# A change to a kernel

A Trainium2 kernel in Tile. Each change is traced through the code before it is run; then its result is given, and at the end why.

## The reference

~~~python
import jax, jax.numpy as jnp
from jax import lax
import numpy as np
D_MODEL = 1024
BATCH = 1
SEQ = 1024
DEPTH = 2
CHUNK = 64
N_A_LAYERS = DEPTH // 2
N_B_LAYERS = DEPTH - N_A_LAYERS
GMLP_BLOCK = 128
GMLP_WIDTH = D_MODEL
GMLP_GROUPS = 8
GMLP_GROUP_DIM = GMLP_WIDTH // GMLP_GROUPS
N_HEADS = 16
HEAD_DIM = D_MODEL // N_HEADS
LEFT_CHUNKS = 8
BAND = (LEFT_CHUNKS + 1) * CHUNK
PAD = LEFT_CHUNKS * CHUNK
REL_CLIP = 128
REL_SIZE = 2 * REL_CLIP + 1
D_FF = ((8 * D_MODEL // 3 + 127) // 128) * 128
CONV_WIDTH = 3
EPS = 1e-6
NEG_INF = -1e30
kernel_name = "hybrid_gmlp_chunkattn_yoco_convffn"
def rmsnorm(x, g):
    xf = x.astype(jnp.float32)
    y = xf * lax.rsqrt(jnp.mean(xf * xf, axis=-1, keepdims=True) + EPS)
    return (y * g.astype(jnp.float32)).astype(x.dtype)
def gmlp_mixer(h, w_in, v_norm_g, w_s, b_s, w_out):
    B, S, _ = h.shape
    z = jax.nn.gelu(h @ w_in)
    u, v = jnp.split(z, 2, axis=-1)
    v = rmsnorm(v, v_norm_g)
    pos_chunk = jnp.arange(GMLP_BLOCK) // CHUNK
    mask = pos_chunk[:, None] >= pos_chunk[None, :]
    w = jnp.where(mask[None], w_s, 0)
    v = v.reshape(B, S // GMLP_BLOCK, GMLP_BLOCK, GMLP_GROUPS, GMLP_GROUP_DIM)
    s = jnp.einsum('gij,bnjgc->bnigc', w, v) + b_s.T[None, None, :, :, None]
    out = u * s.reshape(B, S, GMLP_WIDTH)
    return out @ w_out
def chunk_attention(h, k, v, w_q, rel_bias, w_o):
    B, S, _ = h.shape
    nc = S // CHUNK
    scale = HEAD_DIM ** -0.5
    q = (h @ w_q).reshape(B, nc, CHUNK, N_HEADS, HEAD_DIM) * scale
    qc = jnp.moveaxis(q, 1, 0)
    kp = jnp.pad(k, ((0, 0), (PAD, 0), (0, 0), (0, 0)))
    vp = jnp.pad(v, ((0, 0), (PAD, 0), (0, 0), (0, 0)))
    qi = jnp.arange(CHUNK)[:, None]
    kj = jnp.arange(BAND)[None, :]
    rel_idx = jnp.clip(qi - kj + PAD, -REL_CLIP, REL_CLIP) + REL_CLIP
    bias = rel_bias[:, rel_idx].astype(jnp.float32)
    def one_chunk(args):
        c, qb = args
        start = c * CHUNK
        kb = lax.dynamic_slice_in_dim(kp, start, BAND, axis=1)
        vb = lax.dynamic_slice_in_dim(vp, start, BAND, axis=1)
        sc = jnp.einsum('bqhd,bkhd->bhqk', qb, kb).astype(jnp.float32) + bias
        valid = (start - PAD + jnp.arange(BAND)) >= 0
        sc = jnp.where(valid[None, None, None, :], sc, NEG_INF)
        p = jax.nn.softmax(sc, axis=-1).astype(vb.dtype)
        return jnp.einsum('bhqk,bkhd->bqhd', p, vb)
    o = lax.map(one_chunk, (jnp.arange(nc), qc))
    o = jnp.moveaxis(o, 0, 1).reshape(B, S, N_HEADS * HEAD_DIM)
    return o @ w_o
def conv_ffn(h, w_in, conv_w, conv_b, w_down):
    a = h @ w_in
    C = a.shape[-1]
    a = lax.conv_general_dilated(
        a, conv_w[:, None, :].astype(a.dtype), window_strides=(1,),
        padding=[(CONV_WIDTH - 1, 0)], dimension_numbers=('NWC', 'WIO', 'NWC'),
        feature_group_count=C) + conv_b
    up, gate = jnp.split(a, 2, axis=-1)
    return (jax.nn.silu(gate) * up) @ w_down
def setup_inputs(seed: int = 0) -> dict:
    key = jax.random.key(seed)
    ks = jax.random.split(key, 20)
    nrm = lambda k, shape, s: jax.random.normal(k, shape, jnp.float32) * s
    gain = lambda k, shape: 1.0 + nrm(k, shape, 0.02)
    HD = N_HEADS * HEAD_DIM
    return {
        "x": nrm(ks[0], (BATCH, SEQ, D_MODEL), 1.0),
        "a_norm_g": gain(ks[1], (N_A_LAYERS, D_MODEL)),
        "a_w_in": nrm(ks[2], (N_A_LAYERS, D_MODEL, 2 * GMLP_WIDTH), D_MODEL ** -0.5),
        "a_v_norm_g": gain(ks[3], (N_A_LAYERS, GMLP_WIDTH)),
        "a_w_s": nrm(ks[4], (N_A_LAYERS, GMLP_GROUPS, GMLP_BLOCK, GMLP_BLOCK), GMLP_BLOCK ** -0.5),
        "a_b_s": 1.0 + nrm(ks[5], (N_A_LAYERS, GMLP_GROUPS, GMLP_BLOCK), 0.01),
        "a_w_out": nrm(ks[6], (N_A_LAYERS, GMLP_WIDTH, D_MODEL), GMLP_WIDTH ** -0.5),
        "kv_norm_g": gain(ks[7], (D_MODEL,)),
        "w_kv": nrm(ks[8], (D_MODEL, 2 * HD), D_MODEL ** -0.5),
        "b_norm_g": gain(ks[9], (N_B_LAYERS, D_MODEL)),
        "b_w_q": nrm(ks[10], (N_B_LAYERS, D_MODEL, HD), D_MODEL ** -0.5),
        "b_rel_bias": nrm(ks[11], (N_B_LAYERS, N_HEADS, REL_SIZE), 0.5),
        "b_w_o": nrm(ks[12], (N_B_LAYERS, HD, D_MODEL), HD ** -0.5),
        "f_norm_g": gain(ks[13], (DEPTH, D_MODEL)),
        "f_w_in": nrm(ks[14], (DEPTH, D_MODEL, 2 * D_FF), D_MODEL ** -0.5),
        "f_conv_w": nrm(ks[15], (DEPTH, CONV_WIDTH, 2 * D_FF), CONV_WIDTH ** -0.5),
        "f_conv_b": nrm(ks[16], (DEPTH, 2 * D_FF), 0.01),
        "f_w_down": nrm(ks[17], (DEPTH, D_FF, D_MODEL), D_FF ** -0.5),
        "final_norm_g": gain(ks[18], (D_MODEL,)),
    }
def reference(x, a_norm_g, a_w_in, a_v_norm_g, a_w_s, a_b_s, a_w_out,
              kv_norm_g, w_kv, b_norm_g, b_w_q, b_rel_bias, b_w_o,
              f_norm_g, f_w_in, f_conv_w, f_conv_b, f_w_down, final_norm_g):
    B, S, _ = x.shape
    h = x
    k_shared = v_shared = None
    for l in range(DEPTH):
        if l < N_A_LAYERS:
            h = h + gmlp_mixer(rmsnorm(h, a_norm_g[l]), a_w_in[l], a_v_norm_g[l],
                               a_w_s[l], a_b_s[l], a_w_out[l])
        else:
            if l == N_A_LAYERS:
                kv = rmsnorm(h, kv_norm_g) @ w_kv
                k_shared, v_shared = jnp.split(kv, 2, axis=-1)
                k_shared = k_shared.reshape(B, S, N_HEADS, HEAD_DIM)
                v_shared = v_shared.reshape(B, S, N_HEADS, HEAD_DIM)
            j = l - N_A_LAYERS
            h = h + chunk_attention(rmsnorm(h, b_norm_g[j]), k_shared, v_shared,
                                    b_w_q[j], b_rel_bias[j], b_w_o[j])
        h = h + conv_ffn(rmsnorm(h, f_norm_g[l]), f_w_in[l], f_conv_w[l],
                         f_conv_b[l], f_w_down[l])
    return rmsnorm(h, final_norm_g)
_drawn_inputs = setup_inputs
def setup_inputs(seed=0):
    import zlib
    import numpy as np
    out = dict(_drawn_inputs(seed))
    spreads = {}
    factors = {'a_norm_g': 2.825,
     'a_v_norm_g': 6.2,
     'a_b_s': 8.0,
     'kv_norm_g': 8.0,
     'b_norm_g': 8.0,
     'f_norm_g': 3.267,
     'f_conv_b': 6.822,
     'final_norm_g': 8.412,
     'b_rel_bias': 3.492}
    for name, (base, spread) in spreads.items():
        noise = np.random.default_rng([zlib.crc32(name.encode()), seed]).standard_normal(out[name].shape)
        drawn = base * np.exp(spread * noise) if base else spread * noise
        out[name] = __import__('jax').numpy.asarray(drawn.astype(out[name].dtype))
    for name, factor in factors.items():
        out[name] = (out[name] * factor).astype(out[name].dtype)
    return out
~~~

## The kernel

This version passes the check below. Parts that the changes do not touch are left out, as marked.

~~~python
from contextlib import ExitStack
from itertools import chain, cycle
import numpy as np
import concourse.bass as bass
import concourse.tile as tile
from concourse import mybir
from concourse._compat import with_exitstack
F32 = mybir.dt.float32
F32R = mybir.dt.float32r
AF = mybir.ActivationFunctionType
ALU = mybir.AluOpType
AX = mybir.AxisListType
PSUM = bass.MemoryType.PSUM
DRAM = bass.MemoryType.DRAM
P = 128
T = 1024
D = 1024
H = 512
KD = D // P
NB = T // P
FF = 2816
# ... lines 22 to 28 stand in the diff
C_AG, C_VG, C_KVG, C_BG, C_FG = 0, 8, 16, 24, 32
C_CW = 48
C_CB = C_CW + 2 * 3 * 2 * NF
C_B256 = C_CB + 2 * 2 * NF
C_N = C_B256 + NH
def f32(ap):
    return ap.bitcast(F32)
@with_exitstack
def trunk(ctx: ExitStack, tc: tile.TileContext, x, a_win, a_wv, a_wst, a_bs, a_wout, w_kv, w_q, w_o,
          f_win, f_wdown, bias, cst, consts, fgain, out):
    nc = tc.nc
    V, S, G = nc.vector, nc.scalar, nc.gpsimd
    ctx.enter_context(tc.manual_schedule(engines={mybir.EngineType.PE}))
    clock, pending, inside = [0.0], [], [False]
    behind = {}
# ... lines 44 to 51 left out
    def put_off(us, fn):
        pending.append((clock[0] + us, len(pending), fn))
        pending.sort(key=lambda e: e[0])
# ... lines 55 to 57 left out
    cp = ctx.enter_context(tc.tile_pool(name="cp", bufs=1))
    yp = ctx.enter_context(tc.tile_pool(name="yp", bufs=16))
    wp = ctx.enter_context(tc.tile_pool(name="wp", bufs=4))
    dp = ctx.enter_context(tc.tile_pool(name="dp", bufs=1, space=DRAM))
    psum = {}
    def open_psum(n, bufs, small=4):
# ... lines 64 to 66 left out
    def open_small(bufs=4):
# ... lines 68 to 90 left out
    cc = cp.tile([P, C_N], F32, name="cc")
# ... lines 92 to 100 left out
    def col(c):
        return cc[:, c:c + 1]
    def split(hi, lo, src, eng=V):
        behind[S] = S.copy(hi, src)
        return eng.tensor_tensor(lo, src, f32(hi), op=ALU.subtract)
# ... lines 106 to 112 left out
    def load_w(src, gain=None, pool=None, new=None, lo=None, raw=None, at=None):
# ... lines 114 to 125 left out
        return tuple(Halves(t) for t in zip(*ws))
    def proj(ps, w, xs):
        for _ in products(ps, w, xs, range(KD), KD - 1):
            pass
    def products(ps, w, xs, ks, last, first=0):
# ... lines 131 to 145 left out
    halves = [slice(0, H), slice(H, T)]
# ... lines 147 to 150 left out
        behind[G] = G.tensor_tensor(r[:, :n], v[:, :n], mhalf[:, :n], op=ALU.pow)
        return r
    def spread(r, pool, eng=None):
# ... lines 154 to 170 left out
    def square_sum(acc, h, m, pool, cs=slice(0, H), apart=False, eng=(2,)):
        if m < 2:
            acc.append(pool.tile([P, H], F32, tag="acc", name="acc", bufs=accs[0]))
# ... lines 174 to 178 left out
        if m == KD - 1 and apart:
            acc.append(sq)
            return
        a = acc[0 if m == KD - 1 else m % 2][:, cs]
        (G if m in eng else V).tensor_tensor(a, a, sq, op=ALU.add)
        if m == KD - 2 and not (apart and cs.start):
            V.tensor_tensor(a, a, acc[1][:, cs], op=ALU.add)
    def rstd_rows(acc, pool, then, cs=slice(0, H)):
        pt = psS("pm")
        sums = [acc[0][:, cs], *([acc[1][:, cs]] if len(acc) > 2 and cs.start else []), *acc[2:]]
        n = (cs.stop - cs.start) // P
        for k, a in enumerate(sums):
            for i in range(n):
                nc.tensor.matmul(pt[:, i:i + 1], a[:, i * P:(i + 1) * P], ones[:, 0:1], start=k == i == 0,
                                 stop=k == len(sums) - 1, skip_group_check=True)
# ... lines 194 to 206 left out
    def norm(h, acc, t, X):
        def scale(r):
            bc = spread(r, npl, S)
            def tile_k(k):
                y = h[k][:, halves[t]]
                V.tensor_tensor(y, y, bc, op=ALU.mult)
                X[f"B{1 + k // 4}{1 + t}"][k % 4] = b = new_y()
                split(*b, y, V if k % 2 else G)
            def sums(k):
                (y11, y12), (y21, y22) = [[h[i][:, hs] for hs in halves] for i in (k, k + 4)]
                V.tensor_tensor(y11, y12, y11, op=ALU.subtract)
                V.tensor_tensor(y12, y22, y12, op=ALU.subtract)
                V.tensor_tensor(y22, y22, y11, op=ALU.subtract)
                G.tensor_tensor(y21, y21, y22, op=ALU.subtract)
            for i in range(KD):
# ... lines 222 to 228 stand in the diff
    tpool, late = {}, []
    def new_x():
        return {n: [None] * 4 for n in ("B12", *RIGHT.values())}
    def new_t():
        return tuple(tpool["p"].tile([P, H], F32R, tag=n, name=n) for n in ("th", "tl"))
    def norm_first(h, acc, gain, X, waits=(4.0, 6.0), lo=None):
        def scale(r):
            bc = spread(r, npl)
            def tile_k(k):
                y = h[k][:, halves[0]]
                V.scalar_tensor_tensor(y, y, col(gain + k), bc, op0=ALU.mult, op1=ALU.mult)
                X["B21" if k >= 4 else "B11"][k % 4] = b = new_y()
                split(*b, y, lo or (V if k % 2 else G))
            for k in range(KD):
                put_off(0.9 * k, lambda k=k: tile_k(k))
        put_off(waits[0], lambda: rstd_rows(acc, npl, lambda r: put_off(waits[1], lambda: scale(r))))
    def norm_second(h, acc, gain, X, wait=3.6):
        def scale(r):
            bc = spread(r, npl, S)
            def ys_of(k):
                return [[h[i][:, hs] for hs in halves] for i in (k, k + 4)]
            def part(n, k, new, y, eng=V):
                X[n][k] = b = new()
                split(*b, y, eng)
            def row(work, parts):
                for k, fn in enumerate(work):
                    fn(k)
# ... lines 256 to 258 left out
            def scaled(k):
                y = h[k][:, halves[1]]
                V.scalar_tensor_tensor(y, y, col(gain + k), bc, op0=ALU.mult, op1=ALU.mult)
            def t1(k):
                (y11, y12), _ = ys_of(k)
                V.tensor_tensor(y11, y12, y11, op=ALU.subtract)
            def t2(k):
# ... lines 266 to 268 left out
                (V if k == 3 else G).tensor_tensor(y21, y21, y22, op=ALU.subtract)
# ... lines 270 to 276 left out
        put_off(wait, lambda: rstd_rows(acc, npl, lambda r: put_off(3.2, lambda: scale(r))))
# ... lines 278 to 289 left out
    def block_sum(A, n, new, eng):
        if n not in A:
            a, b, op = {"S1": ("A21", "A22", ALU.add), "S2": ("S1", "A11", ALU.subtract),
                        "S3": ("A11", "A21", ALU.subtract), "S4": ("A12", "S2", ALU.subtract)}[n]
            a, b = block_sum(A, a, new, eng), block_sum(A, b, new, eng)
            A[n] = new()
            eng.tensor_tensor(A[n], a, b, op=op)
        return A[n]
# ... lines 298 to 300 left out
    npl = npool_ctx.enter_context(tc.tile_pool(name="npl", bufs=3, side="right", reuse_waits="tile"))
    h_all, h = new_h(hp)
    hsave = [dp.tile([KD, P, T], F32, name=f"hsave{i}") for i in range(3)]
# ... lines 304 to 308 left out
    X = new_x()
# ... lines 310 to 319 left out
    rs, rb, vr = [None] * 2, [None] * 2, [None] * 2
    vs = [[h_all[c, t] for c in range(2)] for t in range(2)]
    class Half:
# ... lines 323 to 329 left out
        def load(self, j):
# ... lines 331 to 370 left out
        def norm(self):
            V.tensor_reduce(self.vms, self.vst, axis=AX.X, op=ALU.add)
            vr[self.t] = rstd_of(self.vms, 4, npl)
    class Columns:
        def __init__(self, c):
            self.cs, self.w, self.raw = halves[c], [None] * KD, {}
        def load(self, k, raw=None):
# ... lines 378 to 380 left out
        def split(self, k, lo=V):
            self.w[k] = new_w() if k == KD - 1 else tuple(cw.tile([P, H], F32R, tag=n, name=n) for n in ("ch", "cl"))
            split(*self.w[k], self.raw[k], lo)
    def by_tile(ps, t, n, c, ks=range(KD)):
# ... lines 385 to 391 left out
        for _ in range(n):
# ... lines 393 to 467 left out
    a3 = u_ctx.enter_context(tc.tile_pool(name="a3", bufs=2, reuse_waits="tile"))
    def spatial(g, t):
# ... lines 470 to 472 left out
        vh, vl = (a3.tile([P, H], F32R, tag=n, name=n) for n in ("vh", "vl"))
# ... lines 474 to 491 left out
    def out_sums(m):
        rows = [a3.tile([P, T], F32, tag="sr", name="sr") for _ in range(2)]
        for i in range(2):
            nc.sync.dma_start(rows[i], a_wout[m + 4 * i].rearrange("p k c -> p (k c)"))
        A = {f"A{n + 1}{k + 1}": rows[n][:, halves[k]] for n in range(2) for k in range(2)}
# ... lines 497 to 524 left out
    def out_a(after):
# ... lines 526 to 530 left out
        with tc.tile_pool(name="dxa", bufs=4, reuse_waits="tile") as dx, \
                tc.tile_pool(name="dua", bufs=2, side="right", reuse_waits="tile") as du:
# ... lines 533 to 537 left out
            def load(p, what, i):
# ... lines 539 to 550 left out
            def make():
# ... lines 552 to 558 left out
                eng = G if what == "x" and (p in (6, 7, 5, 3) or p == 1 and i % 2) else V
                with tc.issue_after(order[S].ins) if order else ExitStack(), \
                        tc.issue_after(order[V].ins) if order and eng is V else ExitStack():
                    lo = split(*parts, raw.pop(item), eng)
# ... lines 563 to 567 left out
            s1, acc = [None] * 4, [[], []]
            def whole(p, m, ps):
                (h11, h12), (h21, h22) = ([h[i][:, hs] for hs in halves] for i in (m, m + 4))
                if p == 1:
                    s1[m] = du.tile([P, H], F32, tag="s1", name="s1", bufs=4)
# ... lines 573 to 610 left out
    def ffn(l, X):
        gs = {n: dp.tile([P, NP, H], F32, name=f"g{n}{l}") for n in RIGHT.values()}
        ds = {f"S{i}": dp.tile([P, NP, H], F32, name=f"dS{i}{l}") for i in range(1, 5)}
# ... lines 614 to 617 left out
        tpool["p"] = left.enter_context(tc.tile_pool(name=f"tp{l}", bufs=12, reuse_waits="tile"))
# ... lines 619 to 622 left out
        def open_right():
            catch_up()
            npool_ctx.close()
            f["S"] = right.enter_context(tc.tile_pool(name=f"fS{l}", bufs=4, side="right", reuse_waits="tile"))
# ... lines 627 to 637 left out
        def load(j):
# ... lines 639 to 643 left out
        def make():
# ... lines 645 to 655 left out
            src = block_sum(blocks[j], p if x else LEFT[p], lambda: f["S"].tile([P, H], F32, tag="S", name="S"), V)
# ... lines 657 to 664 left out
        def conv(j, part):
            src, c = state[j]["ps"][part], part * NF + j
# ... lines 667 to 686 left out
        def down_sums(q):
            rows = [next(rings["d"]) for _ in range(2)]
# ... lines 689 to 691 left out
            A = {f"A{n + 1}{k + 1}": rows[k][:, halves[n]] for n in range(2) for k in range(2)}
# ... lines 693 to 743 left out
    def down(l, gs, ds, hold, after, aside={}):
        wd = f_wdown[l].rearrange("(q e p) c -> p q e c", e=2, p=P)
        with tc.tile_pool(name=f"dx{l}", bufs=4, reuse_waits="tile") as dx, \
                tc.tile_pool(name=f"du{l}", bufs=2, side="right", reuse_waits="tile") as du, ExitStack() as entry:
# ... lines 748 to 752 left out
            def load(p, q):
                n = min(2, NP - q)
                g, d = (dx.tile([P, 2, H], F32, tag="raw", name="raw") if (sets[0] % 4 >= 2) != (sets[0] >= 20) else new_raw([P, 2, H])
                        for _ in range(2))
                sets[0] += 1
                src = {1: wd[:, q:q + n, 0, halves[0]], 2: wd[:, q:q + n, 1, halves[0]],
                       4: wd[:, q:q + n, 1, halves[1]]}
                with tc.issue_after(behind["down"].ins) if sets[0] > 1 else ExitStack():
                    nc.sync.dma_start(d[:, :n, :], src[p] if p in src else ds[LEFT[p]][:, q:q + n, :])
                    behind["down"] = nc.sync.dma_start(g[:, :n, :], gs[RIGHT[p]][:, q:q + n, :])
                for i in range(n):
                    raw[p, q + i] = d[:, i, :], g[:, i, :]
            def make():
                p, q = steps[len(ready)]
                if (p, q) not in raw:
                    load(p, q)
                d, g = raw.pop((p, q))
                w, x = None, new_y()
                if l and len(ready) == len(steps) - 1:
                    w = tuple(du.tile([P, H], F32R, tag=n, name=n, bufs=1) for n in ("wlh", "wll"))
                w = w or new_w()
                for parts, src in ((w, d), (x, g)):
                    with tc.issue_after(order[S].ins) if S in order else ExitStack(), \
                            tc.issue_after(order[V].ins):
                        order[V] = split(*parts, src)
                    order[S] = behind[S]
                ready.append((w, x))
            order = {V: behind["turn"]}
            s1, acc = [None] * 4, [[], []]
            def whole(p, m, ps, cs=slice(0, H), sums=None):
                (h11, h12), (h21, h22) = ([h[i][:, hs] for hs in halves] for i in (m, m + 4))
                if p == 1:
                    s1[m] = du.tile([P, H], F32, tag="s1", name="s1", bufs=4)
                    S.copy(s1[m], ps)
                    return
                if p in (6, 7):
# ... lines 789 to 795 stand in the diff
                behind["h"] = V.tensor_tensor(x, ps[:, cs], x, op=ALU.add)
                if not l:
                    (nc.scalar if t else nc.sync).dma_start(hsave[1][m + 4 * (p in (5, 4)), :, halves[t]], x)
                square_sum(sums or acc[t], x, k, npl, cs, bool(sums))
            accs[0] = 4
            bank = {b: [psum[n][i][:, hs] for hs in halves for n in ("up", "gate")] for i, b in enumerate("ab")}
            for n, (p, q) in enumerate(steps):
                while len(ready) < min(n + 4, len(steps)):
                    make()
                if n in range(8, 24, 2):
                    k = n // 2 - 4
                    for hs in halves:
                        nc.sync.dma_start(h[k][:, hs], hold[k, :, hs])
# ... lines 809 to 815 stand in the diff
                def tiles(m, todo, cs=slice(0, H)):
                    ps, ms = bank[b][m], slice(m * P, (m + 1) * P)
                    for k in todo:
                        q = steps[k][1]
                        (wh, wl), (xh, xl) = ready[k]
                        for i, (w, x) in enumerate(((wh, xh), (wl, xh), (wh, xl))):
                            nc.tensor.matmul(ps[:, cs], w[:, ms], x[:, cs], start=q == i == 0 and p in (1, 6, 5, 4),
                                             stop=q == NP - 1 and i == 2, skip_group_check=True)
                            tick(cs.stop - cs.start)
                    return ps
                if n == len(steps) - end and l:
                    for cs in (slice(0, H // 2), slice(H // 2, H)):
                        sums = list(acc[1])
                        for m in range(4):
                            whole(p, m, tiles(m, range(n, n + end), cs), cs, sums)
                        after(1, sums, cs)
# ... lines 832 to 843 left out
                if p in (4, 3):
                    after(int(p == 3), acc[int(p == 3)])
# ... lines 846 to 848 left out
        nonlocal h_ctx, h_all, h
        h_ctx = ExitStack()
        hp = h_ctx.enter_context(tc.tile_pool(name="hb", bufs=1, side="right", reuse_waits="tile"))
        h_all, h = new_h(hp)
        open_n(l)
    def open_n(l):
        nonlocal npool_ctx, npl
        npool_ctx = ExitStack()
# ... lines 857 to 879 stand in the diff
    TEES = {"T1": (0, 0), "T2": (1, 1), "T3": (0, 1), "T4": (1, 0)}
    def values():
        order = (1, 2, 3, 6, 7, 5, 4)
        pairs = [new_raw([P, 2, H]) for _ in range(2)]
        s1 = [r[:, j, :] for r in pairs for j in range(2)]
        x4 = vx.tile([P, 4, H], F32, tag="x", name="x", bufs=1)
        x = [x4[:, m, :] for m in range(4)]
        bank, wv, xt = [None] * 4, {}, {}
        def weight(p, k):
            raw = vx.tile([P, H], F32, tag="raw", name="raw")
            w = wv[p, k] = tuple(vw.tile([P, H], F32R, tag=n, name=n) for n in ("vwh", "vwl"))
            n = LEFT[p]
            if n in va:
                nc.sync.dma_start(raw, va[n][k])
                split(*w, raw)
                return
            i, k = 4 * int(n[1]) - 4, k + 4 * int(n[2]) - 4
            nc.sync.dma_start(raw.rearrange("p (m c) -> p m c", c=P), value_rows(i, k, 4))
            c = col(C_KVG + k)
            S.activation(w[0], raw, AF.Copy, scale=c)
            V.scalar_tensor_tensor(w[1], raw, c, f32(w[0]), op0=ALU.mult, op1=ALU.subtract)
        def operand(p, m):
            n, ms = RIGHT[p], slice(m * P, (m + 1) * P)
            if n in X:
                return [tuple(a[:, ms] for a in X[n][k]) for k in range(4)]
            return [tuple(a[:, k, :] for a in xt[p, m]) for k in range(4)]
        def tee(p, m):
# ... lines 907 to 921 stand in the diff
            elif p == 2:
                out(0, 0, m, ps)
            elif p == 3:
                V.tensor_tensor(x[m], ps, s1[m], op=ALU.add)
            elif p == 6:
                V.tensor_tensor(x[m], ps, x[m], op=ALU.add)
# ... lines 928 to 937 stand in the diff
            weight(*todo.pop(0))
        for n, (p, m) in enumerate(steps):
            if p in (2, 6, 4) and m == 0:
                yield
            if todo:
                weight(*todo.pop(0))
            if n + 2 < len(steps):
# ... lines 945 to 947 left out
            while RIGHT[p] in X and None in X[RIGHT[p]] or RIGHT[p] in TEES and (p, m) not in xt:
                pending.pop(0)[2]()
            for k, (xh, xl) in enumerate(operand(p, m)):
                wh, wl = wv[p, k]
                for i, (a, b) in enumerate(((xh, wh), (xh, wl), (xl, wh))):
                    nc.tensor.matmul(bank[m], a, b, start=p not in (2, 7) and k == i == 0, stop=k == 3 and i == 2,
                                     skip_group_check=True)
                    tick()
            whole(p, m, bank[m])
    rows = [(slice(0, 64), slice(64, P)), (slice(64, P), slice(0, 64))]
# ... lines 958 to 964 stand in the diff
        for tl, off in ((QE[c], P), (KM[c], P + T)):
            for hs in halves:
                e = places()
                nc.sync.dma_start(e[oth], consts[oth, off + hs.start:off + hs.stop])
                S.copy(tl[oth, hs], e[oth])
    parts = {(0, what): [dp.tile([P, T], F32, name=f"{what}0{n}") for n in ("hi", "lo")] for what in "qk"}
    def part(what, hi, lo, ps):
        if what == "q":
            S.mul(hi, ps, 0.125)
            V.scalar_tensor_tensor(lo, ps, 0.125, f32(hi), op0=ALU.mult, op1=ALU.subtract)
        else:
            S.copy(hi, ps)
            V.tensor_tensor(lo, ps, f32(hi), op=ALU.subtract)
    def stage(hd, cs, what="mes"):
        p, c = divmod(hd, 2)
        own, oth = rows[c]
        q, k = parts[p, "q"], parts[p, "k"]
        if "e" in what:
            G.memset(f32(QE[c][own.stop % P:own.stop % P + 1, cs]), 0.0)
        for n, dst, src in (("m", KM[c][own], k[0]), ("e", QE[c][own], q[0]), ("s", QS[c][own], q[0]), ("s", QS[c][oth], q[1]),
                            ("s", KS[c][own], k[1]), ("s", KS[c][oth], k[0])):
            if n in what:
                src = src[own, cs]
                nc.sync.dma_start(f32(dst[:, cs]), src if src.dtype == F32 else f32(src))
    class Max:
        def __init__(self, hd, bt, ma, mb, mr, junk):
            self.hd, self.c, self.bt, self.ma, self.mb, self.mr, self.junk = hd, hd % 2, bt, ma, mb, mr, junk
        def block(self, b):
            c, bt, ma, mb = self.c, self.bt, self.ma, self.mb
            q = QE[c][:, b * P:(b + 1) * P]
            n2 = 1 if b == 0 else 2
            k0 = max(b - 4, 0)
            ps = psS("mx")[:, 0:n2 * P]
            nc.tensor.matmul(ps, q, KM[c][:, (b + 1 - n2) * P:(b + 1) * P], start=True, stop=True)
            tick(ps.shape[1])
            V.tensor_tensor_reduce(self.junk()[:, :n2 * P], ps, bt[:, (2 - n2) * P:2 * P], 1.0, -3e38, op0=ALU.add, op1=ALU.max,
                                   accum_out=mb[:, b:b + 1])
            if b >= 2:
                ps = psS("mx")[:, 0:(b - 1 - k0) * P]
                nc.tensor.matmul(ps, q, KM[c][:, k0 * P:(b - 1) * P], start=True, stop=True)
                tick(ps.shape[1])
                V.reduce_max(ma[:, b:b + 1], ps, axis=AX.X)
            if b == NB - 1:
                V.scalar_tensor_tensor(mb[:, 2:], ma[:, 2:], col(C_B256 + self.hd), mb[:, 2:], op0=ALU.add, op1=ALU.max)
        def row(self):
            row = 64 if self.c == 0 else 0
# ... lines 1011 to 1020 left out
    with tc.tile_pool(name="vt", bufs=3, reuse_waits="tile") as vt, tc.tile_pool(name="vx", bufs=3, reuse_waits="tile") as vx, \
            tc.tile_pool(name="vw", bufs=6, reuse_waits="tile") as vw:
        w2 = {what: weights(0, what) for what in "qk"}
        put_off(8.0, lambda: constant_rows(0, lambda: npl.tile([P, H], F32, tag="f", name="e")))
        ys = [None] * 2
        def first_max():
            place = h_all[1, 1]
            mx = Max(0, load_bias(1, 0, place[:, 0, 0:2 * P]), place[:, 1, 0:NB], place[:, 1, NB:2 * NB], lambda: mr0,
                     lambda: place[:, 2, 0:2 * P])
            for b in range(NB):
                put_off(3.0 + 1.4 * b, lambda b=b: mx.block(b))
            put_off(16.0, mx.row)
        for t, _ in enumerate(values()):
            if t == 2:
                for hs in halves:
                    stage(0, hs, "s")
                continue
            ys[t] = X["B11"] + X["B21"] if t == 0 else X["B12"] + X["B22"]
            for what in "qk":
                ps = psS("qk")
                proj(ps, w2[what], ys[t])
                both = [npl.tile([P, H], F32R, tag="acc", name=f"{what}{n}", bufs=4) for n in ("hi", "lo")]
                part(what, *both, ps)
                for d, a in zip(parts[0, what], both):
                    nc.sync.dma_start(d[:, halves[t]], f32(a))
            stage(0, halves[t], "me")
            if t:
                raw1 = new_raw([P, KD, P])
                w1 = {what: weights(1, what, raw1) for what in "qk"}
                put_off(12.0, first_max)
# ... lines 1051 to 1053 left out
    osave = dp.tile([2, KD, P, T], F32, name="osave")
    dens = [[[dp.tile([2, H], F32, name=f"{n}{p}{t}") for n in ("den", "rden")] for t in range(2)] for p in range(KD - 1)]
    bt = bt_ctx.enter_context(tc.tile_pool(name="bt", bufs=3, reuse_waits="tile"))
    def operand(p, what, w, t):
        hs = halves[t]
        ps = psP("qkv")
        yield from products(ps, w, ys[t], range(KD), LAST)
        if t == 0:
            parts[p, what] = [bt.tile([P, T], F32R, tag=f"t{n}", name=f"t{n}") for n in ("hi", "lo")]
        part(what, *(a[:, hs] for a in parts[p, what]), ps)
    close_psum()
    LAST = KD - 1
    os_ = [[None] * KD, [None] * KD]
    def psO(name):
        return psum["a"].tile([P, H], F32, tag="po", name=name)
# ... lines 1069 to 1075 stand in the diff
    hr = {}
    with tc.tile_pool(name="b1", bufs=1, reuse_waits="tile") as b1, \
            tc.tile_pool(name="b2", bufs=2, reuse_waits="tile") as b2, \
# ... lines 1079 to 1086 stand in the diff
            G.memset(f32(VL[c][:, :, oth]), 0.0)
        def heads():
            order = [(p, what) for p in range(1, KD) for what in "qk"]
            w = w1["q"]
            for n, (p, what) in enumerate(order):
                nw = w1["k"] if n == 0 else weights(*order[n + 1]) if n + 1 < len(order) else None
# ... lines 1093 to 1102 stand in the diff
                       lambda: b1.tile([P, 2 * P], F32, tag="junk", name="junk"))
        def new_bias(n, hd):
            return load_bias(n, hd, b2.tile([P, 2 * P], F32, tag=f"bias{n}", name="bias"))
        marks = [None] * 3
        class Head:
            def __init__(self, hd, bt, done):
                self.hd, self.c, self.bt, self.done = hd, hd % 2, bt, done
                self.po = [None, None]
                self.p = {}
            def score(self, kb):
                c, bt = self.c, self.bt
                nq = min(5, NB - kb)
                n2 = min(2, nq)
                ks = slice(kb * P, (kb + 1) * P)
# ... lines 1117 to 1120 left out
                def product(a, b):
                    ps = psS("st")[:, :b - a]
                    cols = slice(q0 + a, q0 + b)
                    nc.tensor.matmul(ps, KM[c][:, ks], QE[c][:, cols], start=True, stop=False)
                    tick(b - a)
                    nc.tensor.matmul(ps, KS[c][:, ks], QS[c][:, cols], start=False, stop=True)
# ... lines 1127 to 1129 left out
                marks[0] = V.tensor_tensor(pf[:, :n2], near[:, :n2], bt[:, :n2], op=ALU.add)
                S.activation(pf[:, :n2], pf[:, :n2], AF.Exp)
                if nq > 2:
                    far = near[:, n2:] if nq <= 4 else product(n2, n)
                    S.activation(pf[:, n2:n], far, AF.Exp, bias=col(C_B256 + self.hd))
                ph = b3.tile([P, 5 * P], F32R, tag="ph", name="ph")
                pl = b3.tile([P, 5 * P], F32R, tag="pl", name="pl")
                marks[1] = S.copy(ph[:, :n], pf[:, :n])
                marks[2] = G.tensor_tensor(pl[:, :n], pf[:, :n], f32(ph[:, :n]), op=ALU.subtract)
                self.p[kb] = (ph, pl)
            def value(self, kb):
                c, (ph, pl) = self.c, self.p.pop(kb)
                q0 = kb * P
                lo_end = q0 + min(5, NB - kb) * P
                for t, (a, b) in enumerate(((q0, min(lo_end, H)), (max(q0, H), lo_end))):
# ... lines 1145 to 1159 left out
        class Pair:
# ... lines 1161 to 1163 left out
            def done(self, c, t, po):
                own, oth = rows[c]
                if c == 0:
                    self.o[t] = b2.tile([P, H], F32, tag="o", name="o")
                    self.den[t] = b2.tile([P, H], F32, tag="den", name="den")
                p = self.p
                if p < LAST:
                    row = slice(oth.start, oth.start + 1)
                    S.copy(self.den[t][row], po[row])
                    nc.sync.dma_start(dens[p][t][0][c:c + 1], self.den[t][row])
                else:
                    S.copy(self.den[t][own], po[oth])
# ... lines 1176 to 1178 left out
                o, den = self.o[t], self.den[t]
                stays = t == 0 and p >= LAST - 1
                if p == LAST and t == 0:
                    os_[t][p] = oh, ol = new_y()
                elif not stays:
                    oh, ol = (b1.tile([P, H], F32R, tag=n, name=n) for n in ("oh", "ol"))
                def piece(i):
                    cs = slice(i * P, (i + 1) * P)
                    with tc.issue_after(marks[0].ins):
                        V.reciprocal(den[:, cs], den[:, cs])
                    V.tensor_tensor(o[:, cs], o[:, cs], den[:, cs], op=ALU.mult)
                    if i == 3:
                        split(oh, ol, o)
                        if t:
                            store()
                def turned():
                    with tc.issue_after(marks[0].ins):
# ... lines 1196 to 1198 left out
                    for i in range(2):
                        nc.sync.dma_start(den[rows[i][0]], r[i].partition_broadcast(64))
                    put_off(waits[1], scale)
                def scale():
                    with tc.issue_after(marks[0].ins):
                        V.tensor_tensor(o, o, den, op=ALU.mult)
                    if stays:
                        os_[t][p] = new_y()
                        split(*os_[t][p], o)
                        return
                    split(oh, ol, o)
                    put_off(2.5 if p < LAST - 1 else 0, store)
                def store():
                    nc.sync.dma_start(osave[0, p, :, halves[t]], f32(oh))
                    nc.sync.dma_start(osave[1, p, :, halves[t]], f32(ol))
                if p == LAST:
# ... lines 1215 to 1229 stand in the diff
            next(fill)
            early += 1
        def output(todo):
            for m, ks, bank, aside in todo:
                ps = bank("wo")
                yield from products(ps, ws[m], os_[0], ks, ks[-1] if aside else None, ks[0])
                if aside:
                    V.tensor_tensor(hr[m], ps, hr[m], op=ALU.add)
                else:
                    outs[m] = ps
        def load_hr(i):
            place = f32(bt.tile([P, T], F32R, tag=("thi", "tlo")[i % 2], name="hr"))
            for j in range(2):
                hr[2 * i + j] = place[:, halves[j]]
                with tc.issue_after(behind["row"].ins):
                    nc.sync.dma_start(hr[2 * i + j], hsave[1][2 * i + j, :, halves[0]])
        outs, head, waiting, ws = {}, None, [], {}
        loads = {100: 2, 102: 3, 106: 4, 109: 5, 112: 0, 115: 1, 118: 6, 122: 7}
        left = 2 * 6 * KD * LAST - early
        ends = 13 * NB
        mid, end = {1: (1,), 2: (3,), 3: (5,), 4: (7,)}, {0: (0,), 1: (2,), 2: (4,), 3: (6,)}
        for s in range(NH * NB):
            hd, i = divmod(s, NB)
            p, c = divmod(hd, 2)
            if i == 0:
                if c == 0:
                    pair = Pair(p)
                head = Head(hd, bs.pop(hd), pair.done)
                mx = None
# ... lines 1259 to 1262 left out
            if s == ends:
                for _ in fill:
                    pass
                for k in range(LAST - 2):
                    load_o(k, 0)
                for i2 in (1, 2):
                    load_hr(i2)
                fill = output([(m, range(LAST - 2), psP, True) for m in (2, 3, 4, 5)] +
                              [(m, range(LAST), psP, False) for m in (0, 1)])
            if s == ends + 6:
                load_o(LAST - 2, 0)
            if s in loads:
                m = loads[s]
                with ExitStack() as after:
                    for ins in marks:
# ... lines 1278 to 1283 stand in the diff
            head.score(i)
            waiting.append((head, i))
            if i == 0 and hd + 1 < NH:
                mx = new_max(hd + 1)
                if hd:
                    stage(hd + 1, halves[1])
            if i == LAG + 1 and hd + 1 < NH:
# ... lines 1291 to 1297 stand in the diff
                next(fill, None)
            if hd + 1 < NH:
# ... lines 1300 to 1306 stand in the diff
            for _ in range(n - n // 2):
                next(fill, None)
            if mx:
                for b in end.get(i, ()):
                    mx.block(b)
        for _ in fill:
            pass
        two = range(LAST - 2, LAST)
        fill = output([(7, range(LAST), psS, True), *((m, two, psS, False) for m in (2, 3, 4)), (6, range(LAST), psO, False),
                       (5, two, psS, False)])
        for h0, b in waiting:
            for _ in range(14):
                next(fill)
            h0.value(b)
        for _ in fill:
            pass
        catch_up()
# ... lines 1324 to 1331 stand in the diff
                if t == 0:
                    ps = outs.get(m) or psP("wo")
                    for _ in products(ps, ws[m], os_[0], [LAST], LAST, 0 if m in outs else LAST):
                        pass
                    if m == 5:
                        for k in range(KD):
                            nc.sync.dma_start(h[k][:, halves[1]], hsave[1][k, :, halves[1]])
                else:
                    ps = psP("wo")
                    proj(ps, ws[m], os_[t])
                add = V.tensor_tensor(h[m][:, halves[t]], ps, h[m][:, halves[1]] if t else hr[m], op=ALU.add)
                if m == 5:
                    behind["res"] = add
                nc.sync.dma_start(hsave[2][m, :, halves[t]], h[m][:, halves[t]])
                square_sum(acc, h[m][:, halves[t]], m, npl)
            (norm_second if t else norm_first)(h, acc, C_FG + KD, X)
# ... lines 1348 to 1353 left out
        ps = psS("fin")
# ... lines 1355 to 1364 left out
    def final(n, acc, cs=slice(0, H)):
        if not fg:
            for j in range(2):
                fg.append(yp.tile([P, H], F32, tag="yl", name="fg"))
                nc.scalar.dma_start(fg[j], fgain[halves[j]].partition_broadcast(P))
        i0, blocks = cs.start // P, range(cs.start // P, cs.stop // P)
        def rows(r, i, j):
            ps, o = back(n, i, j), new_o()
            with tc.issue_after(behind["h"].ins):
# ... lines 1374 to 1391 left out
    gs, ds = ffn(1, X)
# ... lines 1393 to 1443 left out
def kernel(**inputs):
# ... lines 1445 to 1448 left out
    for name, a in arrays_of(inputs).items():
        a = np.ascontiguousarray(a)
        arrays[f"in_{name}"] = a
        args.append(nc.dram_tensor(f"in_{name}", a.shape, mybir.dt.from_np(a.dtype), kind="ExternalInput").ap())
    args.append(nc.dram_tensor("out_0", (T, D), F32, kind="ExternalOutput").ap())
# ... lines 1454 to 1457 left out
~~~

## The check

Each version is built for the chip and then run in the instruction-level simulator with its race detector on. The run must end, and the outputs must be finite and agree with the reference within bounds. A version can fail by a data race, a semaphore race, a deadlock, NaN or inf, wrong values, a read of memory that it has not written, or a refusal by the build. The simulator fills memory that was never written with NaN and refuses most reads of bytes that still belong to an earlier tile. Tile gives a tile its slot at its first write; tiles of one tag take their slots in the order in which the code first writes them, while other ready work may be reordered; a deadlock over slots is found when the kernel is built.

## Change 1, to the kernel above

~~~diff
--- before.py
+++ after.py
@@ -22,7 +22,7 @@
 NF = FF // P
 NP = NF // 2
 NH = 16
-START = 56
+START = 64
 LAG = 2
 EPS = 1e-6
 NEG = -1e30
@@ -222,7 +222,7 @@
                 put_off(0.9 * i, lambda k=(i + 4 * t) % KD: tile_k(k))
             if t:
                 for k in range(4):
-                    put_off(7.5 + 2.2 * k, lambda k=k: sums(k))
+                    put_off(7.5 + 4.5 * k, lambda k=k: sums(k))
         put_off(9.0 if t else 8.5, lambda: rstd_rows(acc, npl, lambda r: put_off(2.9 if t else 6.0, lambda: scale(r))))
     LEFT = {1: "A11", 2: "A12", 3: "S4", 4: "A22", 5: "S1", 6: "S2", 7: "S3"}
     RIGHT = {1: "B11", 2: "B21", 3: "B22", 4: "T4", 5: "T1", 6: "T2", 7: "T3"}
@@ -789,7 +789,7 @@
                     u = du.tile([P, H], F32, tag="u", name="u")
                     V.tensor_tensor(u, ps, s1[m], op=ALU.add)
                     for x in ((h12,) if p == 6 else (h21, h22)):
-                        behind["adds"] = G.tensor_tensor(x, x, u, op=ALU.add)
+                        G.tensor_tensor(x, x, u, op=ALU.add)
                     return
                 x, t, k = {2: (h11, 0, m), 5: (h22, 1, m), 4: (h21, 0, m + 4), 3: (h12, 1, m + 4)}[p]
                 x = x[:, cs]
@@ -809,7 +809,8 @@
                 if n == 24:
                     entry.close()
                 if n in aside:
-                    aside[n]()
+                    for fn in aside[n]:
+                        fn()
                 b = "a" if p in (1, 2, 5, 3) else "b"
                 if n > len(steps) - end:
                     continue
@@ -857,23 +858,31 @@
         npl = npool_ctx.enter_context(tc.tile_pool(name=f"nd{l}", bufs=3, side="right", reuse_waits="tile"))
     gs, ds = ffn(0, X)
     open_n(0)
-    vd = [dp.tile([NB, P, D], F32, name=f"v{n}") for n in ("hi", "lo")]
+    vd = dp.tile([NB, P, D], F32, name="vd")
     va = {f"S{i}": dp.tile([4, P, H], F32, name=f"vA{i}") for i in range(1, 5)}
     X = {n: [None] * 4 for n in ("B11", "B21", "B12", "B22")}
     def value_rows(n, k, width=KD):
         return w_kv[KD + n:KD + n + width, :, k, :].rearrange("m p c -> p m c")
-    def value_sums(k):
-        rows = [vs.tile([P, T], F32, tag="vr", name="vr") for _ in range(2)]
+    held = {}
+    def value_load(k):
+        held[k] = [vs.tile([P, T], F32, tag="vr", name="vr") for _ in range(2)]
         for j in range(2):
-            nc.sync.dma_start(rows[j].rearrange("p (m c) -> p m c", c=P), value_rows(0, k + 4 * j))
-            c = C_KVG + k + 4 * j
-            with tc.issue_after(behind["adds"].ins):
-                G.tensor_tensor(rows[j], rows[j], cc[:, c:c + 1].broadcast_to([P, T]), op=ALU.mult)
-        A = {f"A{n + 1}{j + 1}": rows[j][:, halves[n]] for n in range(2) for j in range(2)}
-        for n in va:
-            nc.sync.dma_start(va[n][k], block_sum(A, n, lambda: vs.tile([P, H], F32, tag="vS", name="vS", bufs=8), G))
+            nc.sync.dma_start(held[k][j].rearrange("p (m c) -> p m c", c=P), value_rows(0, k + 4 * j))
+    def value_gain(k):
+        rows = held[k]
+        for j in range(2):
+            S.mul(rows[j], rows[j], col(C_KVG + k + 4 * j))
+        held[k] = {f"A{n + 1}{j + 1}": rows[j][:, halves[n]] for n in range(2) for j in range(2)}
+    def value_sum(k, n):
+        nc.sync.dma_start(va[n][k], block_sum(held[k], n, lambda: vs.tile([P, H], F32, tag="vS", name="vS", bufs=8), G))
+    aside = {}
+    for k, (load, first) in enumerate(((24, 28), (28, 36), (38, 48), (48, 57))):
+        aside[load] = [lambda k=k: value_load(k)]
+        aside[first - 1] = [lambda k=k: value_gain(k)]
+        for i in range(4):
+            aside[first + 2 * i] = aside.get(first + 2 * i, []) + [lambda k=k, i=i: value_sum(k, f"S{i + 1}")]
     with tc.tile_pool(name="vs", bufs=4, side="right", reuse_waits="tile") as vs:
-        down(0, gs, ds, hsave[0], lambda t, acc: norm(h, acc, t, X), {46 + 7 * k: lambda k=k: value_sums(k) for k in range(4)})
+        down(0, gs, ds, hsave[0], lambda t, acc: norm(h, acc, t, X), aside)
     close_psum()
     def weights(p, what, raw=None):
         return load_w(w_q[p] if what == "q" else w_kv[p], C_BG if what == "q" else C_KVG, raw=raw)
@@ -907,15 +916,13 @@
             if RIGHT[p] in TEES:
                 xt[p, m] = b = [vt.tile([P, 4, P], F32R, tag=n, name=n) for n in ("vth", "vtl")]
                 split(*b, h_all[TEES[RIGHT[p]]][:, :, m * P:(m + 1) * P], G if m % 2 else V)
-        def out(n, t, m, src, eng=V):
-            hi, lo = (npl.tile([P, H], F32R, tag="acc", name=a, bufs=4) for a in ("vh", "vl"))
-            split(hi, lo, src, eng)
-            for d, a in zip(vd, (hi, lo)):
-                nc.sync.dma_start(d[4 * t + m, :, halves[n]], f32(a))
-        def added(ps, b):
-            c = npl.tile([P, H], F32, tag="f", name="c")
-            V.tensor_tensor(c, ps, b, op=ALU.add)
-            return c
+        def out(n, t, m, ps, b=None):
+            c = npl.tile([P, H], F32, tag="acc", name="c", bufs=4)
+            if b is None:
+                S.copy(c, ps)
+            else:
+                V.tensor_tensor(c, ps, b, op=ALU.add)
+            nc.sync.dma_start(vd[4 * t + m, :, halves[n]], c)
         def whole(p, m, ps):
             if p == 1:
                 S.copy(s1[m], ps)
@@ -928,10 +935,10 @@
             elif p == 7:
                 V.tensor_tensor(s1[m], ps, s1[m], op=ALU.add)
             elif p == 5:
-                out(1, 1, m, added(ps, s1[m]), G)
-                out(0, 1, m, added(ps, x[m]))
+                out(1, 1, m, ps, s1[m])
+                out(0, 1, m, ps, x[m])
             else:
-                out(1, 0, m, added(ps, s1[m]))
+                out(1, 0, m, ps, s1[m])
         todo = [(p, k) for p in order for k in range(4)]
         steps = [(p, m) for p in order for m in range(4)]
         for _ in range(4):
@@ -958,7 +965,7 @@
     b0_ctx, bt_ctx = ExitStack(), ExitStack()
     open_raw(3)
     b0 = b0_ctx.enter_context(tc.tile_pool(name="b0", bufs=1, reuse_waits="tile"))
-    QE, QS, KM, KS = ([b0.tile([P, T], F32R, name=f"{n}0")] for n in ("qe", "qs", "km", "ks"))
+    KS, QE, QS, KM = ([b0.tile([P, T], F32R, name=f"{n}0")] for n in ("ks", "qe", "qs", "km"))
     mr0 = b0.tile([NB, P], F32R, name="mr0")
     def constant_rows(c, places):
         oth = rows[c][1]
@@ -1069,7 +1076,7 @@
     def psP(name):
         return psum["a"].tile([P, H], F32, tag="pr", name=name)
     def load_o(k, t, pool=None, at=None):
-        os_[t][k] = oh, ol = at or (tuple(pool.tile([P, H], F32R, tag=n, name=n, bufs=KD - 2) for n in ("oh", "ol")) if pool
+        os_[t][k] = oh, ol = at or (tuple(pool.tile([P, H], F32R, tag=n, name=n, bufs=KD - 3) for n in ("oh", "ol")) if pool
                                     else new_y())
         nc.sync.dma_start(f32(oh), osave[0, k, :, halves[t]])
         behind["o"] = nc.sync.dma_start(f32(ol), osave[1, k, :, halves[t]])
@@ -1079,8 +1086,7 @@
             tc.tile_pool(name="b3", bufs=3, reuse_waits="tile") as b3:
         for place, n in ((QE, "qe"), (QS, "qs"), (KM, "km"), (KS, "ks")):
             place.append(b1.tile([P, T], F32R, name=f"{n}1"))
-        VH, VL = ([b1.tile([P, NB, P], F32R, name=f"{n}{c}") for c in range(2)] for n in ("vh", "vl"))
-        put_off(7.0, lambda: constant_rows(1, lambda: b2.tile([P, H], F32, tag="o", name="e")))
+        VH, VL = ([(b1 if c else bt).tile([P, NB, P], F32R, name=f"{n}{c}", bufs=1) for c in range(2)] for n in ("vh", "vl"))
         for c in range(2):
             oth = rows[c][1]
             G.memset(f32(VH[c][:, :, oth]), 1.0)
@@ -1093,10 +1099,10 @@
                 for t in range(2):
                     yield from operand(p, what, w, t)
                 w = nw
-        def stage_v(hd):
-            for dst, a in zip((VH, VL), vd):
-                nc.sync.dma_start(f32(dst[hd % 2][:, :, rows[hd % 2][0]]),
-                                  a[:, :, hd * 64:(hd + 1) * 64].rearrange("b p c -> p b c"))
+        def stage_v(hd, wait):
+            vh, vl = (v[hd % 2][:, :, rows[hd % 2][0]] for v in (VH, VL))
+            nc.sync.dma_start(f32(vl), vd[:, :, hd * 64:(hd + 1) * 64].rearrange("b p c -> p b c"))
+            put_off(wait, lambda: split(vh, vl, f32(vl), G))
         def new_max(hd):
             st = [b2.tile([P, NB], F32, tag=n, name=n) for n in ("ma", "mb")]
             return Max(hd, bm.pop(hd), *st, lambda: b2.tile([NB, P], F32R, tag="mr", name="mr", bufs=1),
@@ -1215,15 +1221,19 @@
                     for i in range(4):
                         put_off(0, lambda i=i: piece(i))
                     return
-                waits = (8.0, 8.0) if stays else (9.0, 9.0 if p < LAST - 1 else 6.5)
+                waits = (8.0, 8.0) if stays else (10.5, 9.0 if p < LAST - 1 else 6.5)
                 few = b2.tile([P, 8], F32, tag="few", name="few")
                 nc.sync.dma_start(few.rearrange("p (c a) -> p c a", c=2), dens[p][t][0].rearrange("c (p a) -> p c a", a=4))
                 put_off(waits[0], turned)
         open_psum(H, 2)
+        tags = cycle(("o", "o", "den", "den"))
+        constant_rows(1, lambda: b2.tile([P, H], F32, tag=next(tags), name="e"))
         for hs in halves:
-            stage(1, hs)
-        stage_v(0)
+            stage(1, hs, "me")
         bs, bm = {0: new_bias(0, 0)}, {1: new_bias(1, 1)}
+        stage_v(0, 8.0)
+        for hs in halves:
+            stage(1, hs, "s")
         fill = heads()
         early = 0
         while pending or early < START:
@@ -1278,6 +1288,9 @@
                         after.enter_context(tc.issue_after(ins.ins))
                     ws[m] = load_w(w_o[m], new=None if s < ends else new_y, at=None if m < 6 else (QE[0], KM[0]) if m == 7 else
                                    [bt.tile([P, T], F32R, tag=n, name=n) for n in ("thi", "tlo")])
+            if s == NH * NB - 4:
+                for k, a in enumerate((QS[0], VH[0].rearrange("p n c -> p (n c)"), VL[0].rearrange("p n c -> p (n c)"))):
+                    load_o(k, 1, at=[a[:, hs] for hs in halves])
             if s == NH * NB - 6:
                 for i2 in (0, 3):
                     load_hr(i2)
@@ -1291,7 +1304,7 @@
                 bs[hd + 1] = new_bias(0, hd + 1)
                 if hd + 2 < NH:
                     bm[hd + 2] = new_bias(1, hd + 2)
-                stage_v(hd + 1)
+                stage_v(hd + 1, 6.0)
             if i == 6 and hd + 2 < NH:
                 stage(hd + 2, halves[0])
             for _ in range(n // 2):
@@ -1300,7 +1313,7 @@
                 for b in mid.get(i, ()):
                     mx.block(b)
                 if i == 5:
-                    put_off(0.5, mx.row)
+                    put_off(1.2, mx.row)
             if len(waiting) > LAG:
                 h0, b = waiting.pop(0)
                 h0.value(b)
@@ -1324,8 +1337,8 @@
     open_h("b")
     X = new_x()
     with tc.tile_pool(name="wo", bufs=2, reuse_waits="tile") as wop:
-        for k in range(KD):
-            load_o(k, 1, wop, [(QS, KS)[k][0][:, hs] for hs in halves] if k < 2 else None)
+        for k in range(3, KD):
+            load_o(k, 1, wop)
         for t in range(2):
             acc = []
             for m in range(KD):
~~~

### Trace

1. Hunks in order.
 - `START` goes from 56 to 64.
 - `norm`: the `sums` delay goes from 2.2 to 4.5 per k.
 - `whole` in `down`: `behind["adds"]` is gone.
 - `down`: `aside[n]` is now a list of functions.
 - `vd` becomes one DRAM tile. `value_sums` splits into `value_load`, `value_gain` and `value_sum`, scheduled by a new dict `aside` (pool `vs`, tags `vr` with 4 slots and `vS` with 8; DRAM `va`).
 - `out`: one F32 tile of tag `acc` in place of a hi/lo pair; `added` is gone.
 - `b0`: tile order changes. `load_o`: 5 buffers rather than 6.
 - `VH[0]`, `VL[0]` move to `bt`; `constant_rows(1)` moves later in the code and runs at once.
 - `stage_v`: loads f32 into VL, then splits on chip after a delay.
 - `turned` waits 10.5; the opening stages are reordered.
 - At `NH * NB - 4`, `load_o` for k 0 to 2 goes into QS[0], VH[0], VL[0]; the final loop loads k 3 to 7. `mx.row` delay is 1.2.

2. `START`, `norm` delays. `START` only counts `next(fill)` calls before the heads, and `left = ... - early` follows it. `put_off(7.5 + 4.5 * k, ...)` gives 7.5, 12, 16.5 and 21 after the scale. `values` drains through `while ... None in X[RIGHT[p]] ...: pending.pop(0)[2]()`. For the T operands, which read `h_all`, `sums` must come before `tee` in code order. `tee`'s caller is in lines 945 to 947, which are left out, so this stays open. The order of p, with T2 first at p 6, puts twelve steps of matmuls before it.

3. `behind["adds"]`. Its only printed reader was `tc.issue_after(behind["adds"].ins)` in the old `value_sums`, also removed. Nothing printed is left hanging.

4. The `aside` dict, run by hand. The pairs are (24, 28), (28, 36), (38, 48), (48, 57).
 - k=0: `aside[24] = [load 0]`, `aside[27] = [gain 0]`. The inner loop then appends S1 at 28, S2 at 30, S3 at 32 and S4 at 34.
 - k=1: load is 28. The line is `aside[load] = [lambda k=k: value_load(k)]`, an assignment and not an append. Key 28 already holds `value_sum(0, "S1")`. Is it kept? Only the inner loop uses `aside.get(first + 2 * i, []) + [...]`; the load line does not. After it, `aside[28] == [load 1]`, so `value_sum(0, "S1")` is gone. Then gain 1 goes at 35 and S1 to S4 at 36, 38, 40, 42.
 - k=2: load is 38, and `aside[38]` held `value_sum(1, "S2")`. It is replaced by load 2. Gain 2 goes at 47; sums at 48, 50, 52, 54.
 - k=3: load is 48, and `aside[48]` held `value_sum(2, "S1")`. It is replaced by load 3. Gain 3 goes at 56; sums at 57, 59, 61, 63.
 Three calls are lost: (0, S1), (1, S2), (2, S1).

5. Does another line write those DRAM pieces? The only printed store into `va` is in `value_sum`: `nc.sync.dma_start(va[n][k], block_sum(held[k], n, ...))`. For k=0 the S2 call at n=30 recurses through `block_sum(A, "S1", ...)`, so the SBUF tile S1 is computed and cached in `A`. The DMA stores only the requested name, S2, into `va["S2"][0]`; `va["S1"][0]` is not stored. Likewise S4 of k=1 at n=42 builds S2 on chip and stores only S4. For k=2, S2 at n=50 builds S1 and stores S2. So `va["S1"][0]`, `va["S1"][2]` and `va["S2"][1]` get no write.

6. Are they read? In `values`, `todo` covers every p in `order` and k in 0..3. `weight(p, k)` has `n = LEFT[p]`, `if n in va: nc.sync.dma_start(raw, va[n][k])`. `LEFT[5]` is "S1" and `LEFT[6]` is "S2". In order (1, 2, 3, 6, 7, 5, 4), the first bad read is `weight(6, 1)`, fetching `va["S2"][1]`; then `weight(5, 0)` and `weight(5, 2)`. Each is unconditional and does not depend on any schedule. The tiles are otherwise partly written; only those [P, H] pieces are bare. The simulator holds NaN there.

7. Does any step index hide the functions? `if n in aside` sits before the `continue`, and 7 passes of 11 give 77 steps, so keys up to 63 all run. The list loop calls what is in the dict and no more. Slots: `vr` has 4; load 2 at 38 needs k=0's pair, whose last use is S4 at 34, and load 3 at 48 needs k=1's, last used at 42. `vS` has 8 against 4 tiles per k. No cycle over slots appears. `S.mul` with a [P, 1] column is an activation scale, legal on ScalarE by the Trainium skill's ScalarE page.

8. `out`. `S.copy(c, ps)` and `V.tensor_tensor(c, ps, b)` each have one PSUM input, which VectorE allows. The index `vd[4 * t + m, :, halves[n]]` matches the old one, so all of `vd` is written.

9. `stage_v`. The DMA fills `f32(vl)`; the later `split(vh, vl, f32(vl), G)` copies to `vh` on S, then subtracts in place on G, all in SBUF, with identical element positions. Head 0: the loop `while pending or early < START` drains pending before any head. A middle head: staged at i=3 and first used by value block 0 of the next head at its i=2. Between them lie about 6400 score columns and roughly 9600 value columns plus fill, over 6 µs at 2.4 GHz. VL of the same parity was last read at i=1 of the current head, before i=3.

10. Late `load_o`. s=124 is i=4 of head 15, with c=1. QS[0] was last read at s=119, and VH[0], VL[0] at s=121 (LAG 2), all earlier in code. `osave` rows 0 to 2 are long stored. Slices are [P, 512] F32R. The final loop's 5 tiles match `bufs=KD - 3`.

11. `constant_rows(1)`. It takes four places, tags o, o, den, den, with two slots each. It writes rows 0:64 of QE[1] and KM[1]; `stage(1, hs, "me")` then zeroes row 0 of QE[1], which `Max.row` fills later. In the `wo` phase `bt` gains 8 KiB and `wop` loses 4; the full total cannot be formed from the printed lines.

12. Weighing. The one certain fault is step 4: `aside[load] = [...]` erases three stores, and `weight(6, 1)` is the first to read DRAM that the kernel never wrote. It is met on every schedule, in the value projection. NaN is its consequence rather than a separate fault. The forecast is a failure as a read of never-written memory, which could also be reported as NaN.

Verdict before the run: it reads memory that it has not written, or goes out of bounds (chance of passing: 3 in 100).

### Result

The version produced NaN or inf.

~~~text
NonfiniteError: vA2_6356 has 65536 nan elements, 100%
~~~

## Trying a fix

Step 4 found the overwrite of `aside[load]`, and steps 5 and 6 its first reader. `vA2_6356` is `va["S2"]`; 65536 = 128 * 512 elements is one [P, H] piece, `va["S2"][1]`, wholly NaN when `weight(6, 1)` fetches it. Appending the load keeps all three lost stores.

~~~diff
--- before.py
+++ after.py
@@ -878,5 +878,5 @@
     aside = {}
     for k, (load, first) in enumerate(((24, 28), (28, 36), (38, 48), (48, 57))):
-        aside[load] = [lambda k=k: value_load(k)]
+        aside[load] = aside.get(load, []) + [lambda k=k: value_load(k)]
         aside[first - 1] = [lambda k=k: value_gain(k)]
         for i in range(4):
~~~

Keys 28, 38 and 48 now hold the earlier sum and then the load, so all sixteen pieces of `va` are stored. The gain keys 27, 35, 47 and 56 collide with nothing. Slots suffice: the pair for load 2 is free after 34, that for load 3 after 42. The remaining risk is a later fault that the NaN hid, in `stage_v`, the late `load_o` or the delayed `sums`; the traced orders favour a pass. Chance of passing: 89 in 100.

The patched version passed the check.

The run confirms that with the earlier list kept at `load` the check passes; the patched version was not run on a chip. The patch cures the fault: the three lost stores run again, with no added wait and no part of the change given up. `aside[first - 1]` is also a plain assignment; its keys 27, 35, 47 and 56 meet no filled one, so it needs no mending here. No hunk of the change was tested alone.

## Why change 1 failed

The rule that decides the case is in the code: each piece of a DRAM tile that an unconditional load fetches needs a store before it, and a plain assignment to a dict key discards the list already there. Before the change, one `value_sums(k)` call stored all four names, under the separate keys 46, 53, 60 and 67. A chip would be harmed: the loads would take whatever DRAM held, so the values would be wrong (not run).

The trace in hindsight. Step 4 decided it, and steps 5 and 6 carried it to `weight(6, 1)`; these three hold against the code.

The kind of failure differs from the forecast. Step 12 has "a failure as a read of never-written memory"; the run reported NaN. Step 12 did allow that it "could also be reported as NaN".

The count of 77 steps in step 7 and the value columns in step 9 rest on left-out lines. The patched version passed, so the open doubts of step 2 (the order of `sums` before `tee`) and step 11 (the space in `wo`) did not fail it in the check. The trace named no second fault, and the run showed none.

To carry over. When work is scheduled through a dict keyed by step numbers, list every key by hand and look for a plain assignment onto a key already filled. Then check that each DRAM piece a later loop loads still has its store; a value cached in SBUF does not count as one.
